# Choice of the weight unit whose low-part split runs on GpSimd in the expert stage

A Trainium2 kernel in raw Bass, reviewed for correctness before it was run.

## The reference

~~~python
import jax, jax.numpy as jnp
from jax import lax
import numpy as np
D_MODEL = 1024
BATCH = 1
SEQ = 1024
DEPTH = 1
CHUNK = 64
Q_BLOCK = 2 * CHUNK
N_META = 16
HEAD_DIM = 64
MIX_WIDTH = D_MODEL
ATTN_WIDTH = MIX_WIDTH // 2
CONV_WIDTH = MIX_WIDTH - ATTN_WIDTH
N_ATTN_HEADS = ATTN_WIDTH // HEAD_DIM
N_MIX_GROUPS = MIX_WIDTH // HEAD_DIM
CONV_K = 3
SPLIT_SIZES = (ATTN_WIDTH, ATTN_WIDTH, ATTN_WIDTH, N_ATTN_HEADS, CONV_WIDTH, CONV_WIDTH, CONV_WIDTH)
IN_WIDTH = sum(SPLIT_SIZES)
N_GROUPS = 4
EXPERTS_PER_GROUP = 8
N_EXPERTS = N_GROUPS * EXPERTS_PER_GROUP
TOP_K = 2
D_EXPERT = D_MODEL // 2
MOE_BLOCK = 128
EPS = 1e-6
kernel_name = "hymba_fox_shortconv_hmoe_block"
def rmsnorm(x, g):
    xf = x.astype(jnp.float32)
    y = xf * lax.rsqrt(jnp.mean(xf * xf, axis=-1, keepdims=True) + EPS)
    return (y * g.astype(jnp.float32)).astype(x.dtype)
def forgetting_attention(q, k, v, f_logit):
    bsz, L, H, hd = q.shape
    Lp = -(-L // Q_BLOCK) * Q_BLOCK
    pad = Lp - L
    q = jnp.pad(q, ((0, 0), (0, pad), (0, 0), (0, 0)))
    k = jnp.pad(k, ((0, 0), (0, pad), (0, 0), (0, 0)))
    v = jnp.pad(v, ((0, 0), (0, pad), (0, 0), (0, 0)))
    log_f = jnp.pad(jax.nn.log_sigmoid(f_logit.astype(jnp.float32)), ((0, 0), (0, pad), (0, 0)))
    cum = jnp.cumsum(log_f, axis=1).transpose(0, 2, 1)
    pos = jnp.arange(Lp)
    nb = Lp // Q_BLOCK
    qb = q.reshape(bsz, nb, Q_BLOCK, H, hd).transpose(1, 0, 3, 2, 4)
    cqb = cum.reshape(bsz, H, nb, Q_BLOCK).transpose(2, 0, 1, 3)
    pb = pos.reshape(nb, Q_BLOCK)
    scale = HEAD_DIM ** -0.5
    def block(args):
        qi, ci, pi = args
        s = jnp.einsum('bhqd,bkhd->bhqk', qi, k, preferred_element_type=jnp.float32) * scale
        s = s + ci[..., None] - cum[:, :, None, :]
        s = jnp.where(pos[None, :] <= pi[:, None], s, -jnp.inf)
        p = jax.nn.softmax(s, axis=-1)
        return jnp.einsum('bhqk,bkhd->bqhd', p.astype(v.dtype), v)
    o = lax.map(block, (qb, cqb, pb))
    return o.transpose(1, 0, 2, 3, 4).reshape(bsz, Lp, H, hd)[:, :L]
def short_gated_conv(xc, b_gate, c_gate, w):
    u = c_gate * xc
    L = u.shape[1]
    up = jnp.pad(u, ((0, 0), (CONV_K - 1, 0), (0, 0)))
    z = sum(up[:, i:i + L] * w[i].astype(u.dtype) for i in range(CONV_K))
    return b_gate * z
def hierarchical_moe(h, w_rg, b_rg, w_re, b_re, w_gate, w_up, w_down):
    n_tok, d = h.shape
    g_prob = jax.nn.softmax((h @ w_rg).astype(jnp.float32) + b_rg.astype(jnp.float32), axis=-1)
    g_idx = jnp.argmax(g_prob, axis=-1)
    g_w = jnp.max(g_prob, axis=-1)
    e_logits = ((h @ w_re).astype(jnp.float32) + b_re.astype(jnp.float32)).reshape(n_tok, N_GROUPS, EXPERTS_PER_GROUP)
    e_logits = jnp.take_along_axis(e_logits, g_idx[:, None, None], axis=1)[:, 0]
    top_p, top_i = lax.top_k(jax.nn.softmax(e_logits, axis=-1), TOP_K)
    top_p = top_p / jnp.sum(top_p, axis=-1, keepdims=True)
    weights = g_w[:, None] * top_p
    expert = g_idx[:, None] * EXPERTS_PER_GROUP + top_i
    n_asg = n_tok * TOP_K
    flat_e = expert.reshape(-1)
    flat_tok = jnp.repeat(jnp.arange(n_tok), TOP_K)
    flat_w = weights.reshape(-1)
    order = jnp.argsort(flat_e)
    se, stok, sw = flat_e[order], flat_tok[order], flat_w[order]
    counts = jnp.bincount(flat_e, length=N_EXPERTS)
    starts = jnp.cumsum(counts) - counts
    padded = (counts + MOE_BLOCK - 1) // MOE_BLOCK * MOE_BLOCK
    pad_end = jnp.cumsum(padded)
    pad_start = pad_end - padded
    dest = pad_start[se] + (jnp.arange(n_asg) - starts[se])
    n_blocks = -(-n_asg // MOE_BLOCK) + N_EXPERTS
    rows = n_blocks * MOE_BLOCK
    xbuf = jnp.zeros((rows, d), h.dtype).at[dest].set(h[stok])
    blk_e = jnp.minimum(jnp.searchsorted(pad_end, jnp.arange(n_blocks) * MOE_BLOCK, side='right'), N_EXPERTS - 1)
    def expert_block(args):
        xb, e = args
        return (jax.nn.silu(xb @ w_gate[e]) * (xb @ w_up[e])) @ w_down[e]
    ybuf = lax.map(expert_block, (xbuf.reshape(n_blocks, MOE_BLOCK, d), blk_e)).reshape(rows, d)
    y = ybuf[dest] * sw[:, None].astype(h.dtype)
    return jax.ops.segment_sum(y, stok, num_segments=n_tok)
def setup_inputs(seed: int = 0) -> dict:
    key = jax.random.key(seed)
    ks = jax.random.split(key, 20)
    f32 = jnp.float32
    nrm = lambda k, shape, scale: jax.random.normal(k, shape, f32) * scale
    return {
        'x': nrm(ks[0], (BATCH, SEQ, D_MODEL), 1.0),
        'meta_tokens': nrm(ks[1], (N_META, D_MODEL), 1.0),
        'attn_norm': 1.0 + nrm(ks[2], (DEPTH, D_MODEL), 0.02),
        'w_in': nrm(ks[3], (DEPTH, D_MODEL, IN_WIDTH), D_MODEL ** -0.5),
        'b_forget': jax.random.uniform(ks[4], (DEPTH, N_ATTN_HEADS), f32, 1.0, 4.0),
        'conv_w': nrm(ks[5], (DEPTH, CONV_K, CONV_WIDTH), CONV_K ** -0.5),
        'mix_norm': 1.0 + nrm(ks[6], (DEPTH, MIX_WIDTH), 0.02),
        'w_out': nrm(ks[7], (DEPTH, MIX_WIDTH, D_MODEL), MIX_WIDTH ** -0.5),
        'ffn_norm': 1.0 + nrm(ks[8], (DEPTH, D_MODEL), 0.02),
        'w_router_group': nrm(ks[9], (DEPTH, D_MODEL, N_GROUPS), D_MODEL ** -0.5),
        'b_router_group': nrm(ks[10], (DEPTH, N_GROUPS), 0.01),
        'w_router_expert': nrm(ks[11], (DEPTH, D_MODEL, N_EXPERTS), D_MODEL ** -0.5),
        'b_router_expert': nrm(ks[12], (DEPTH, N_EXPERTS), 0.01),
        'w_gate': nrm(ks[13], (DEPTH, N_EXPERTS, D_MODEL, D_EXPERT), D_MODEL ** -0.5),
        'w_up': nrm(ks[14], (DEPTH, N_EXPERTS, D_MODEL, D_EXPERT), D_MODEL ** -0.5),
        'w_down': nrm(ks[15], (DEPTH, N_EXPERTS, D_EXPERT, D_MODEL), D_EXPERT ** -0.5),
        'final_norm': 1.0 + nrm(ks[16], (D_MODEL,), 0.02),
    }
def reference(x, meta_tokens, attn_norm, w_in, b_forget, conv_w, mix_norm, w_out, ffn_norm,
              w_router_group, b_router_group, w_router_expert, b_router_expert,
              w_gate, w_up, w_down, final_norm):
    bsz = x.shape[0]
    meta = jnp.broadcast_to(meta_tokens[None].astype(x.dtype), (bsz, N_META, D_MODEL))
    h = jnp.concatenate([meta, x], axis=1)
    L = h.shape[1]
    split_at = [int(s) for s in np.cumsum(SPLIT_SIZES)[:-1]]
    for l in range(DEPTH):
        z = rmsnorm(h, attn_norm[l])
        q, k, v, f_logit, xc, b_gate, c_gate = jnp.split(z @ w_in[l], split_at, axis=-1)
        f_logit = f_logit.astype(jnp.float32) + b_forget[l].astype(jnp.float32)
        heads = (bsz, L, N_ATTN_HEADS, HEAD_DIM)
        attn = forgetting_attention(q.reshape(heads), k.reshape(heads), v.reshape(heads), f_logit)
        attn = attn.reshape(bsz, L, ATTN_WIDTH)
        conv = short_gated_conv(xc, b_gate, c_gate, conv_w[l])
        mixed = jnp.concatenate([attn, conv.astype(attn.dtype)], axis=-1)
        mixed = rmsnorm(mixed.reshape(bsz, L, N_MIX_GROUPS, HEAD_DIM),
                        mix_norm[l].reshape(N_MIX_GROUPS, HEAD_DIM)).reshape(bsz, L, MIX_WIDTH)
        h = h + mixed @ w_out[l]
        z = rmsnorm(h, ffn_norm[l]).reshape(bsz * L, D_MODEL)
        ffn = hierarchical_moe(z, w_router_group[l], b_router_group[l], w_router_expert[l],
                               b_router_expert[l], w_gate[l], w_up[l], w_down[l])
        h = h + ffn.reshape(bsz, L, D_MODEL)
    out = rmsnorm(h, final_norm)
    return out[:, N_META:]
_drawn_inputs = setup_inputs
def setup_inputs(seed=0):
    import zlib
    import numpy as np
    out = dict(_drawn_inputs(seed))
    spreads = {}
    factors = {'ffn_norm': 3.03, 'b_router_group': 6.559, 'b_router_expert': 6.368, 'final_norm': 2.858}
    for name, (base, spread) in spreads.items():
        noise = np.random.default_rng([zlib.crc32(name.encode()), seed]).standard_normal(out[name].shape)
        drawn = base * np.exp(spread * noise) if base else spread * noise
        out[name] = __import__('jax').numpy.asarray(drawn.astype(out[name].dtype))
    for name, factor in factors.items():
        out[name] = (out[name] * factor).astype(out[name].dtype)
    return out
~~~

## The kernel before

This version passed the check below.

Parts that the change does not touch are left out, as marked.

~~~python
import concourse.bass as bass
from concourse import mybir
from contextlib import ExitStack, contextmanager
F32 = mybir.dt.float32
F32R = mybir.dt.float32r
BF16 = mybir.dt.bfloat16
I32 = mybir.dt.int32
U32 = mybir.dt.uint32
ACT = mybir.ActivationFunctionType
ALU = mybir.AluOpType
AX = mybir.AxisListType
P = 128
SEQ, META, D = 1024, 16, 1024
L = SEQ + META
NT = SEQ // P
KD = D // P
HEADS, HD = 8, 64
PAIRS = HEADS // 2
AW, CW = 512, 512
Q0, K0, V0, F0, X0, B0, C0 = 0, 512, 1024, 1536, 1544, 2056, 2568
NG, EPG, NE, DE = 4, 8, 32, 512
EPS = 1e-6
NEG = -1e30
LN_AND_EXP = "natural_log_exp_and_others"
BLK = 96
OVB = 2 * SEQ // BLK // 2 * 2 + 2
NBLK = NE + OVB
UNITS, UNIT = 6, 2048
RING = 4
NB_LESS = SEQ // BLK
BANK = 512
CH = 348
LP = 3 * CH
CHUNKS = [(b * CH, CH) for b in range(3)]
# ... lines 35 to 49 left out
class Core:
    def __init__(self, nc):
        self.nc = nc
    def sem(self, name):
        return self.sems.enter_context(self.nc.semaphore(name))
# ... lines 55 to 67 left out
    def sb(self, ctx, name, shape, dt):
        return ctx.enter_context(self.nc.sbuf_tensor(name, shape, dt))
    def ps(self, ctx, name, shape, dt=F32):
        return ctx.enter_context(self.nc.psum_tensor(name, shape, dt))
# ... lines 72 to 101 left out
def norm_and_transpose(c, nc, x, meta_tokens, attn_norm):
    with ExitStack() as ctx:
# ... lines 104 to 115 left out
        ROUNDS = NT // 2
# ... lines 117 to 213 left out
PASSES = 3 * KD
# ... lines 215 to 230 left out
def mixers(c, nc, w_in, b_forget, conv_w):
    GR = [tile_groups(i) for i in range(NT)] * 2
    STEPS = 2 * NT
    before = [sum(len(g) for g in GR[:s]) for s in range(STEPS + 1)]
    NGR = before[-1]
    NPV = STEPS // 2
    TAPS = 3
    FT = CW // P
    assert FT == PAIRS
    WT = 6
    NEXT = WT
    filler = {5 * t + a: (3 + t, 5 * a, min(5 * a + 5, PASSES)) for t in range(3) for a in range(5)}
    filler.update({STEPS - 1: (NEXT, 0, 5), STEPS: (NEXT, 5, 12), STEPS + 1: (NEXT, 12, PASSES)})
    with ExitStack() as ctx:
# ... lines 245 to 268 left out
        F = {n: c.sem("f_" + n) for n in ("w_in", "w_hi", "w_lo", "multiplied", "y_done", "mag_done", "exp_done",
# ... lines 270 to 278 left out
        S = {n: c.sem("a_" + n) for n in names}
# ... lines 280 to 288 left out
        OUTS = [halves, banks(s3), banks(pj), banks(pj), banks(pj), halves, halves]
        COLS = [q_cols, CHUNKS, CHUNKS, CHUNKS, CHUNKS, q_cols, q_cols]
# ... lines 291 to 692 left out
def output_projection(c, nc, x, w_out, ffn_norm, w_rg, b_rg, w_re, b_re):
    NR = NG + NE
    SLOTS = 4
    with ExitStack() as ctx:
# ... lines 697 to 712 left out
        S = {n: c.sem("o_" + n) for n in ("w_hi", "w_lo", "m_hi", "m_lo", "multiplied", "h2_done", "squared", "z2_done",
# ... lines 714 to 722 left out
        ROUNDS = NT // 2
# ... lines 724 to 851 left out
                    pe.wait_ge(S["t_copied"], i * 2 + (n + 2))
                    pe.wait_ge(S["logits_out"], i * 2 + (n + 1))
                    for k in range(KD):
                        mm = nc.tensor.matmul(pl[:, n * P:n * P + NR], z2t[n][:, k * P:(k + 1) * P], wr[:, k, :],
                                              start=k == 0, stop=k == KD - 1)
                    mm.then_inc(S["logits"], 1)
                pe.sem_inc(S["t_copied"], 1)
                pe.sem_inc(S["logits_out"], 1)
                pe.wait_ge(S["m_lo"], 1)
                for k in range(KD):
                    pe.wait_ge(S["w_lo"], k + 1)
                    for b in range(2):
                        mm = product(0, k, b)
                mm.then_inc(S["multiplied"], 1)
                with pe.Fori(0, ROUNDS - 1) as i:
                    for n in range(2):
                        step(i, n, True)
                step(ROUNDS - 1, 0, True)
                step(ROUNDS - 1, 1, False)
def route(c, nc, w_gate, w_up, w_down):
    with ExitStack() as ctx:
        f = lambda name, shape, dt=F32: c.sb(ctx, "r_" + name, shape, dt)
        iota_i = f("iota_i", [P, NE], I32)
        iota_e = f("iota_e", [P, NE])
        lane_i, lane = f("lane_i", [P, 1], I32), f("lane", [P, 1])
        row_i, row_f = f("row_i", [P, BLK], I32), f("row_f", [P, BLK])
        block_i, block_f = f("block_i", [P, NBLK + 1], I32), f("block_f", [P, NBLK + 1])
        limits_i, limits = f("limits_i", [P, NB_LESS], I32), f("limits", [P, NB_LESS])
        gmax, gsum, gw, gi = (f(n, [P, NT]) for n in ("gmax", "gsum", "gw", "gi"))
        gd, geq, goh, pen = (f(n, [P, NT, NG]) for n in ("gd", "geq", "goh", "pen"))
        masked = [f(f"masked{j}", [P, NT, NE]) for j in range(2)]
        eq = f("eq", [P, NT, NE])
        hot = [f(f"hot{j}", [P, NT, NE]) for j in range(2)]
        both = f("both", [P, NT, NE], BF16)
        emax = [f(f"emax{j}", [P, NT]) for j in range(2)]
        eidx = f("eidx", [P, 2, NT])
        ediff, eexp, eden = (f(n, [P, NT]) for n in ("ediff", "eexp", "eden"))
        rank = f("rank", [P, NT, NE])
        run = f("run", [P, NT + 1, NE])
        over = f("over", [P, NE, NB_LESS])
        nov, ovend, ovstart, onee = (f(n, [P, NE]) for n in ("nov", "ovend", "ovstart", "onee"))
        pick = f("pick", [P, NT, NE])
        r2, ovs, full, isov, shift, blk, row, slot = (
            f(n, [P, 2, NT]) for n in ("r2", "ovs", "full", "isov", "shift", "blk", "row", "slot"))
        passes = f("passes", [P, 2 * NT, NB_LESS])
        in_row = f("in_row", [P, 2 * NT, BLK], BF16)
        in_block = f("in_block", [P, 2 * NT, NBLK + 1])
        token_lane = f("token_lane", [P, 2 * NT, NBLK + 1], BF16)
        token_tile = f("token_tile", [P, 2 * NT, NBLK + 1], BF16)
        lanes = f("lanes", [BLK, NBLK + 1])
        ovcmp = f("ovcmp", [P, OVB, NE])
        ove_f = f("ove_f", [P, OVB])
        pairs_f = f("pairs_f", [P, 1])
        p_in = c.ps(ctx, "r_in", [P, BANK])
        p_tot = c.ps(ctx, "r_tot", [P, BANK])
        p_lane = c.ps(ctx, "r_p_lane", [P, BANK])
        p_tile = c.ps(ctx, "r_p_tile", [P, BANK])
        S = {n: c.sem("r_" + n) for n in ("made", "g_ready", "g_exp", "e_ready", "e_exp", "marked", "counted", "placed",
                                          "collected", "w_hi", "w_lo", "own")}
        tile4 = lambda ap: ap.rearrange("p t (g e) -> p t g e", e=EPG)
        with nc.Block() as block:
            @block.gpsimd
            def _(pool):
                nc.gpsimd.iota(iota_i[:], pattern=[[1, NE]], base=0, channel_multiplier=0)
                nc.gpsimd.iota(limits_i[:], pattern=[[BLK, NB_LESS]], base=BLK, channel_multiplier=0)
                nc.gpsimd.iota(row_i[:], pattern=[[1, BLK]], base=0, channel_multiplier=0)
                nc.gpsimd.iota(block_i[:], pattern=[[1, NBLK + 1]], base=0, channel_multiplier=0)
                nc.gpsimd.iota(lane_i[:], pattern=[[0, 1]], base=0, channel_multiplier=1).then_inc(S["made"], 1)
                for j in range(RING):
                    pool.wait_ge(S["w_hi"], j + 1)
                    nc.gpsimd.tensor_tensor(c.wl[j][:], c.raw[j][:], c.wh[j][:].bitcast(F32),
                                            ALU.subtract).then_inc(S["w_lo"], 1)
            @block.sync
            def _(sp):
                for e, j in [(0, j) for j in range(UNITS)] + [(1, j) for j in range(RING)]:
                    if e == 1:
                        sp.wait_ge(S["w_lo"], j + 1)
                    to, src = unit(c.raw[j], j, e, w_gate, w_up, w_down)
                    sp.dma_start(to, src).then_inc(c.raw_in[j], 16)
            @block.scalar
            def _(act):
                def high(j):
                    act.wait_ge(c.raw_in[j], 16)
                    nc.scalar.activation(c.wh[j][:], c.raw[j][:], ACT.Copy).then_inc(S["w_hi"], 1)
                act.wait_ge(S["g_ready"], 1)
                nc.scalar.activation(gd[:], gd[:], ACT.Exp).then_inc(S["g_exp"], 1)
                high(0)
                high(1)
                act.wait_ge(S["e_ready"], 1)
                nc.scalar.activation(eexp[:], ediff[:], ACT.Exp).then_inc(S["e_exp"], 1)
                for j in range(2, RING):
                    high(j)
            @block.tensor
            def _(pe):
                pe.wait_ge(S["marked"], 1)
                nc.tensor.matmul(p_in[:, 0:NT * NE], c.tri[:], both[:].rearrange("p t e -> p (t e)"), start=True, stop=True)
                nc.tensor.matmul(p_tot[:, 0:NT * NE], c.ones_bf[:], both[:].rearrange("p t e -> p (t e)"), start=True,
                                 stop=True).then_inc(S["counted"], 1)
                pe.wait_ge(S["placed"], 1)
                for out, values in ((p_lane, token_lane), (p_tile, token_tile)):
                    for n in range(2 * NT):
                        mm = nc.tensor.matmul(out[0:BLK, 0:NBLK + 1], in_row[:, n, :], values[:, n, :], start=n == 0,
                                              stop=n == 2 * NT - 1)
                mm.then_inc(S["collected"], 1)
            @block.vector
            def _(dve):
                link = Chain(dve, S["own"]).link
                V = nc.vector
                dve.wait_ge(S["made"], 1)
                link(V.tensor_copy(iota_e[:], iota_i[:]))
                for as_float, ints in ((limits, limits_i), (row_f, row_i), (block_f, block_i), (lane, lane_i)):
                    link(V.tensor_copy(as_float[:], ints[:]))
                lg, le = c.logits[:, :, 0:NG], c.logits[:, :, NG:NG + NE]
                wide = lambda ap, n: ap.rearrange("p (t o) -> p t o", o=1).to_broadcast([P, NT, n])
                ids = lambda n: iota_e[:, 0:n].rearrange("p (o e) -> p o e", o=1).to_broadcast([P, NT, n])
                def first_of_max(values, top, eq, index, hot, n):
                    link(V.tensor_reduce(top, values, AX.X, ALU.max))
                    link(V.tensor_tensor(eq, values, wide(top, n), ALU.is_equal))
                    link(V.tensor_scalar(eq, eq, -float(n), float(n), ALU.mult, ALU.add))
                    link(V.tensor_tensor(eq, eq, ids(n), ALU.add))
                    link(V.tensor_reduce(index, eq, AX.X, ALU.min))
                    link(V.tensor_tensor(hot, ids(n), wide(index, n), ALU.is_equal))
                first_of_max(lg, gmax[:], geq[:], gi[:], goh[:], NG)
                V.tensor_tensor(gd[:], lg, wide(gmax[:], NG), ALU.subtract).then_inc(S["g_ready"], 1)
                link(V.tensor_scalar(pen[:], goh[:], -NEG, NEG, ALU.mult, ALU.add))
                link(V.tensor_tensor(tile4(masked[0][:]), tile4(le), pen[:].rearrange("p t (g o) -> p t g o", o=1)
                                     .to_broadcast([P, NT, NG, EPG]), ALU.add))
                first_of_max(masked[0][:], emax[0][:], eq[:], eidx[:, 0, :], hot[0][:], NE)
                link(V.scalar_tensor_tensor(out=masked[1][:], in0=hot[0][:], scalar=2 * NEG, in1=masked[0][:],
                                            op0=ALU.mult, op1=ALU.add))
                first_of_max(masked[1][:], emax[1][:], eq[:], eidx[:, 1, :], hot[1][:], NE)
                V.tensor_tensor(ediff[:], emax[1][:], emax[0][:], ALU.subtract).then_inc(S["e_ready"], 1)
                V.tensor_tensor(both[:], hot[0][:], hot[1][:], ALU.add).then_inc(S["marked"], 1)
                dve.wait_ge(S["g_exp"], 1)
                link(V.tensor_reduce(gsum[:], gd[:], AX.X, ALU.add))
                link(V.reciprocal(gw[:], gsum[:]))
                dve.wait_ge(S["e_exp"], 1)
                link(V.tensor_scalar(eden[:], eexp[:], 1.0, None, ALU.add))
                link(V.reciprocal(eden[:], eden[:]))
                link(V.tensor_tensor(c.weight[:, 0:NT], gw[:], eden[:], ALU.mult))
                link(V.tensor_tensor(c.weight[:, NT:2 * NT], c.weight[:, 0:NT], eexp[:], ALU.mult))
                dve.wait_ge(S["counted"], 1)
                link(V.memset(run[:, 0, :], 0.0))
                for t in range(NT):
                    link(V.tensor_tensor(run[:, t + 1, :], run[:, t, :], p_tot[:, t * NE:(t + 1) * NE], ALU.add))
                link(V.tensor_tensor(rank[:], run[:, 0:NT, :], p_in[:, 0:NT * NE].rearrange("p (t e) -> p t e", e=NE), ALU.add))
                link(V.tensor_tensor(over[:], run[:, NT, :].rearrange("p (e o) -> p e o", o=1).to_broadcast([P, NE, NB_LESS]),
                                     limits[:].rearrange("p (o b) -> p o b", o=1).to_broadcast([P, NE, NB_LESS]), ALU.is_gt))
                link(V.tensor_reduce(nov[:], over[:], AX.X, ALU.add))
                link(V.memset(onee[:], 1.0))
                link(V.tensor_tensor_scan(ovend[:], onee[:], nov[:], 0.0, ALU.mult, ALU.add))
                link(V.tensor_tensor(ovstart[:], ovend[:], nov[:], ALU.subtract))
                for j in range(2):
                    link(V.tensor_tensor(pick[:], hot[j][:], rank[:], ALU.mult))
                    link(V.tensor_reduce(r2[:, j, :], pick[:], AX.X, ALU.add))
                    link(V.tensor_tensor(pick[:], hot[j][:], ovstart[:].rearrange("p (o e) -> p o e", o=1)
                                         .to_broadcast([P, NT, NE]), ALU.mult))
                    link(V.tensor_reduce(ovs[:, j, :], pick[:], AX.X, ALU.add))
                spread = lambda ap, n: ap.rearrange("p (a o) -> p a o", o=1).to_broadcast([P, 2 * NT, n])
                along = lambda ap, n: ap.rearrange("p (o b) -> p o b", o=1).to_broadcast([P, 2 * NT, n])
                flat = lambda ap: ap.rearrange("p j t -> p (j t)")
                link(V.tensor_tensor(passes[:], spread(flat(r2[:]), NB_LESS), along(limits[:], NB_LESS), ALU.is_ge))
                link(V.tensor_reduce(flat(full[:]), passes[:], AX.X, ALU.add))
                link(V.tensor_scalar(isov[:], full[:], 1.0, None, ALU.is_ge))
                link(V.tensor_tensor(shift[:], ovs[:], eidx[:], ALU.subtract))
                link(V.tensor_tensor(shift[:], shift[:], full[:], ALU.add))
                link(V.tensor_scalar(shift[:], shift[:], float(NE - 1), None, ALU.add))
                link(V.tensor_tensor(shift[:], shift[:], isov[:], ALU.mult))
                link(V.tensor_tensor(blk[:], eidx[:], shift[:], ALU.add))
                link(V.scalar_tensor_tensor(out=row[:], in0=full[:], scalar=-float(BLK), in1=r2[:], op0=ALU.mult, op1=ALU.add))
                link(V.tensor_tensor(in_row[:], along(row_f[:], BLK), spread(flat(row[:]), BLK), ALU.is_equal))
                link(V.tensor_tensor(in_block[:], along(block_f[:], NBLK + 1), spread(flat(blk[:]), NBLK + 1), ALU.is_equal))
                link(V.tensor_scalar(token_lane[:], in_block[:], lane[:, 0:1], None, ALU.mult))
                tiles = iota_e[:, 0:NT].rearrange("p (o t z) -> p o t z", o=1, z=1).to_broadcast([P, 2, NT, NBLK + 1])
                V.tensor_tensor(token_tile[:].rearrange("p (j t) b -> p j t b", j=2),
                                in_block[:].rearrange("p (j t) b -> p j t b", j=2), tiles, ALU.mult).then_inc(S["placed"], 1)
                link(V.scalar_tensor_tensor(out=slot[:], in0=blk[:], scalar=float(BLK), in1=row[:], op0=ALU.mult, op1=ALU.add))
                link(V.tensor_copy(c.slot_of[:].rearrange("p (j t) -> p j t", j=2), slot[:]))
                link(V.tensor_tensor(ovcmp[:], ovend[:].rearrange("p (o e) -> p o e", o=1).to_broadcast([P, OVB, NE]),
                                     iota_e[:, 0:OVB].rearrange("p (b o) -> p b o", o=1).to_broadcast([P, OVB, NE]), ALU.is_le))
                link(V.tensor_reduce(ove_f[:], ovcmp[:], AX.X, ALU.add))
                link(V.tensor_scalar(ove_f[:], ove_f[:], float(NE - 1), None, ALU.min))
                link(V.tensor_copy(c.over_expert[:, 0:OVB], ove_f[0:1, :]))
                link(V.tensor_scalar(pairs_f[:], ovend[:, NE - 1:NE], 1.0, 0.5, ALU.add, ALU.mult))
                link(V.tensor_tensor(ovcmp[:, 0, 0:OVB // 2 + 1], pairs_f[:, 0:1].to_broadcast([P, OVB // 2 + 1]),
                                     iota_e[:, 1:OVB // 2 + 2], ALU.is_ge))
                link(V.tensor_reduce(pairs_f[:], ovcmp[:, 0, 0:OVB // 2 + 1], AX.X, ALU.add))
                link(V.tensor_copy(c.over_expert[:, OVB:OVB + 1], pairs_f[0:1, :]))
                dve.wait_ge(S["collected"], 1)
                link(V.tensor_copy(lanes[:], p_lane[0:BLK, 0:NBLK + 1]))
                link(V.scalar_tensor_tensor(out=c.row_tokens[:], in0=p_tile[0:BLK, 0:NBLK + 1], scalar=float(P),
                                            in1=lanes[:], op0=ALU.mult, op1=ALU.add))
def unit(raw, j, e, w_gate, w_up, w_down):
    if j < 4:
        n, part = DE, (w_gate, w_up)[j // 2][0, bass.ds(e, 1), (j % 2) * D // 2:(j % 2 + 1) * D // 2, :]
    else:
        n, part = D, w_down[0, bass.ds(e, 1), (j % 2) * DE // 2:(j % 2 + 1) * DE // 2, :]
    return raw[:].rearrange("p (k n) -> p k n", n=n), part.rearrange("o (k p) n -> p (o k) n", p=P)
def experts(c, nc, tag, pairs, block0, w_gate, w_up, w_down):
    dynamic = pairs is None
    ON_POOL = 4
    BY_DVE = [j for j in range(UNITS) if j != ON_POOL]
    ND = len(BY_DVE)
    raw, wh, wl = c.raw, c.wh, c.wl
    with ExitStack() as ctx:
        xg = [c.sb(ctx, f"{tag}_xg{s}", [BLK, D], F32) for s in range(2)]
        xh = [c.sb(ctx, f"{tag}_xh{s}", [P, KD * BLK], F32R) for s in range(2)]
        xl = [c.sb(ctx, f"{tag}_xl{s}", [P, KD * BLK], F32R) for s in range(2)]
        ids = [c.sb(ctx, f"{tag}_ids{s}", [BLK, 1], I32) for s in range(2)]
        act_g = c.sb(ctx, tag + "_act_g", [BLK, DE], F32)
        hid = c.sb(ctx, tag + "_hid", [BLK, DE], F32)
        hh = c.sb(ctx, tag + "_hh", [P, DE // P * BLK], F32R)
        hl = c.sb(ctx, tag + "_hl", [P, DE // P * BLK], F32R)
        ys = [c.sb(ctx, f"{tag}_ys{s}", [BLK, D], F32) for s in range(2)]
        pg = c.ps(ctx, tag + "_pg", [BLK, BANK])
        pu = c.ps(ctx, tag + "_pu", [BLK, BANK])
        px = c.ps(ctx, tag + "_px", [P, D])
        phid = c.ps(ctx, tag + "_phid", [P, BANK])
        py = c.ps(ctx, tag + "_py", [BLK, D])
        S = {n: c.sem(f"{tag}_{n}") for n in ("w_hi", "lo_dve", "lo_pool", "unit_used", "x_turned", "x_hi", "x_lo",
                                              "silu_done", "h_done", "h_turned", "h_hi", "h_lo",
                                              "y_copied", "ids_ready", "passed")}
        raw_in = [c.sem(f"{tag}_raw_in{j}") for j in range(UNITS)] if dynamic else c.raw_in
        gathered = [c.sem(f"{tag}_gathered{s}") for s in range(2)]
        stored = [c.sem(f"{tag}_stored{s}") for s in range(2)]
        def tiles4(ap):
            return ap.rearrange("p (b n) -> p b n", n=4 * BLK)
        def banks4(ap):
            return ap.rearrange("p (b n) -> p b n", n=BANK)[:, :, 0:4 * BLK]
        def rounds(eng, body, last=None):
            if not dynamic:
                body(0, True)
                with eng.Fori(1, pairs) as i:
                    body(i, False)
                if last:
                    last(pairs)
                return
            n = eng.value_load(c.over_expert[0:1, OVB:OVB + 1], min_val=0, max_val=OVB // 2)
            with eng.If(n > 0):
                body(0, True)
                with eng.If(n > 1):
                    with eng.Fori(1, n) as i:
                        body(i, False)
                with eng.Else():
                    eng.nop()
                if last:
                    last(n)
            with eng.Else():
                eng.nop()
        def done(N):
            return [N * ND + (ND + 1 + BY_DVE.index(j)) if j != ON_POOL else N + 2 for j in range(UNITS)]
        def products(N, j):
            return N * UNITS + (RING + j + 1)
        GATE, UP, DOWN = 1, 3, 5
        def early(first, u, j):
            return first and not dynamic and u == 0 and j < RING
        def lo_sem(j):
            return S["lo_pool"] if j == ON_POOL else S["lo_dve"]
        with nc.Block() as block:
            @block.sync
            def _(sp):
                def load(i, first):
                    for u in range(2):
                        N = i * 2 + u
                        if dynamic:
                            e = sp.value_load(c.over_expert[0:1, bass.ds(N, 1)], min_val=0, max_val=NE - 1)
                        else:
                            e = N
                        for j in range(UNITS):
                            if first and not dynamic and N * UNITS + j < UNITS + RING:
                                continue
                            sp.wait_ge(lo_sem(j), N * ND + (1 + BY_DVE.index(j)) if j != ON_POOL else N + 1)
                            to, src = unit(raw[j], j, e, w_gate, w_up, w_down)
                            sp.dma_start(to, src).then_inc(raw_in[j], 16)
                rounds(sp, load)
            @block.gpsimd
            def _(pool):
                pool.sem_inc(S["lo_pool"], 1)
                def gather(slot, column, n):
                    nc.gpsimd.tensor_copy(ids[slot][:], c.row_tokens[:, column]).then_inc(S["ids_ready"], 1)
                    wait_apart(pool, S["ids_ready"], n, S["passed"])
                    nc.gpsimd.indirect_dma_start(out=xg[slot][:], out_offset=None, in_=c.z2rows[:, :],
                                                 in_offset=bass.IndirectOffsetOnAxis(ap=ids[slot][:, 0:1], axis=0)
                                                 ).then_inc(gathered[slot], 16)
                def body(i, first):
                    for u in range(2):
                        N = i * 2 + u
                        if first and u == 0:
                            gather(0, slice(block0, block0 + 1), 1)
                        pool.wait_ge(S["x_turned"], N + 1)
                        gather(1 - u, bass.ds(N + (block0 + 1), 1), N + 2)
                        j = ON_POOL
                        s = (UNITS * u + j) % RING
                        pool.wait_ge(S["w_hi"], N * UNITS + (j + 1))
                        nc.gpsimd.tensor_tensor(wl[s][:], raw[j][:], wh[s][:].bitcast(F32),
                                                ALU.subtract).then_inc(S["lo_pool"], 1)
                def last(n):
                    pool.wait_ge(gathered[0], n * 16 + 16)
                rounds(pool, body, last)
            @block.scalar
            def _(act):
                def high(N, u, j, first):
                    s = (UNITS * u + j) % RING
                    if early(first, u, j):
                        return
                    act.wait_ge(raw_in[j], N * 16 + 16)
                    act.wait_ge(S["unit_used"], N * UNITS + (j + 1))
                    nc.scalar.activation(wh[s][:], raw[j][:], ACT.Copy).then_inc(S["w_hi"], 1)
                def x_high(k, slot):
                    act.wait_ge(S["x_turned"], k + 2)
                    if not (isinstance(k, int) and k < 2):
                        act.wait_ge(S["unit_used"], products(k - 2, UP))
                    nc.scalar.activation(tiles4(xh[slot][:]), banks4(px[:]), ACT.Copy).then_inc(S["x_hi"], 1)
                def y_out(i, u, N):
                    act.wait_ge(S["unit_used"], products(N, DOWN))
                    act.wait_ge(stored[u], i * 16 + 16)
                    nc.scalar.activation(ys[u][:], py[:], ACT.Copy).then_inc(S["y_copied"], 1)
                    act.wait_ge(S["y_copied"], N + 2)
                    act.dma_start(c.yrows[bass.ds(N * BLK + block0 * BLK, BLK), :], ys[u][:]).then_inc(stored[u], 16)
                def body(i, first):
                    for u in range(2):
                        N = i * 2 + u
                        high(N, u, 0, first)
                        high(N, u, 1, first)
                        if first and u == 0:
                            x_high(0, 0)
                        if not (first and u == 0):
                            y_out(i - (1 - u), 1 - u, N - 1)
                        for j in (2, 3, 4):
                            high(N, u, j, first)
                        act.wait_ge(S["unit_used"], products(N, GATE))
                        act.wait_ge(S["h_done"], N + 1)
                        nc.scalar.activation(act_g[:], pg[:], ACT.Silu).then_inc(S["silu_done"], 1)
                        high(N, u, 5, first)
                        x_high(N + 1, 1 - u)
                        act.wait_ge(S["h_turned"], N + 2)
                        act.wait_ge(S["unit_used"], products(N, -1))
                        nc.scalar.activation(hh[:], phid[:, 0:DE // P * BLK], ACT.Copy).then_inc(S["h_hi"], 1)
                def last(n):
                    y_out(n - 1, 1, n * 2 - 1)
                    for u in range(2):
                        wait_apart(act, stored[u], n * 16 + 16, S["passed"])
                rounds(act, body, last)
            @block.vector
            def _(dve):
                if dynamic:
                    dve.sem_inc(S["lo_dve"], ND)
                else:
                    dve.sem_inc(S["lo_dve"], ND + RING)
                    dve.sem_inc(S["w_hi"], RING)
                dve.sem_inc(S["x_lo"], 1)
                dve.sem_inc(S["h_done"], 1)
                dve.sem_inc(S["h_lo"], 1)
                for u in range(2):
                    dve.sem_inc(stored[u], 16)
                dve.sem_inc(S["y_copied"], 1)
                def low(N, u, j, first):
                    s = (UNITS * u + j) % RING
                    if early(first, u, j):
                        return
                    dve.wait_ge(S["w_hi"], N * UNITS + (j + 1))
                    nc.vector.tensor_tensor(wl[s][:], raw[j][:], wh[s][:].bitcast(F32), ALU.subtract).then_inc(S["lo_dve"], 1)
                def x_low(k, slot):
                    dve.wait_ge(S["x_hi"], k + 1)
                    nc.vector.tensor_tensor(tiles4(xl[slot][:]), banks4(px[:]), tiles4(xh[slot][:]).bitcast(F32),
                                            ALU.subtract).then_inc(S["x_lo"], 1)
                def body(i, first):
                    for u in range(2):
                        N = i * 2 + u
                        for j in BY_DVE:
                            low(N, u, j, first)
                            if first and u == 0 and j == 1:
                                x_low(0, 0)
                        dve.wait_ge(S["silu_done"], N + 1)
                        dve.wait_ge(S["unit_used"], products(N, UP))
                        dve.wait_ge(S["h_turned"], N + 1)
                        nc.vector.tensor_tensor(hid[:], act_g[:], pu[:], ALU.mult).then_inc(S["h_done"], 1)
                        x_low(N + 1, 1 - u)
                        dve.wait_ge(S["h_hi"], N + 1)
                        nc.vector.tensor_tensor(hl[:], phid[:, 0:DE // P * BLK], hh[:].bitcast(F32), ALU.subtract).then_inc(S["h_lo"], 1)
                rounds(dve, body)
            @block.tensor
            def _(pe):
                pe.sem_inc(S["unit_used"], RING)
                pe.sem_inc(S["x_turned"], 1)
                pe.sem_inc(S["h_turned"], 1)
                def turn_x(k, slot, arrived):
                    pe.wait_ge(gathered[slot], arrived)
                    pe.wait_ge(S["x_lo"], k + 1)
                    for t in range(KD):
                        at = t // 4 * BANK + t % 4 * BLK
                        mm = nc.tensor.transpose(px[:, at:at + BLK], xg[slot][:, t * P:(t + 1) * P], c.ident[0:BLK, 0:BLK])
                    mm.then_inc(S["x_turned"], 1)
                def body(i, first):
                    for u in range(2):
                        N = i * 2 + u
                        if first and u == 0:
                            turn_x(0, 0, 16)
                        ready = done(N)
                        pe.wait_ge(S["x_lo"], N + 2)
                        pe.wait_ge(S["h_done"], N + 1)
# ... lines 1253 to 1282 left out
def combine(c, nc, final_norm, out):
    U = 4
    with ExitStack() as ctx:
# ... lines 1286 to 1291 left out
        S = {n: c.sem("e_" + n) for n in ("gain_in", "ids_ready", "summed", "rooted", "done", "own", "own_a", "passed")}
# ... lines 1293 to 1359 left out
def program(nc, x, meta_tokens, attn_norm, w_in, b_forget, conv_w, mix_norm, w_out, ffn_norm, w_router_group,
            b_router_group, w_router_expert, b_router_expert, w_gate, w_up, w_down, final_norm, out, debug=None):
    with ExitStack() as ctx:
# ... lines 1363 to 1372 left out
        c.negcum = nc.dram_tensor("negcum", [HEADS, L], F32, kind="Internal").ap()
# ... lines 1374 to 1387 left out
        c.z2rows = nc.dram_tensor("z2rows", [SEQ, D], F32, kind="Internal").ap()
        c.yrows = nc.dram_tensor("yrows", [NBLK * BLK, D], F32, kind="Internal").ap()
# ... lines 1390 to 1397 left out
        with ExitStack() as wctx:
            c.raw = [c.sb(wctx, f"raw{j}", [P, UNIT], F32) for j in range(UNITS)]
            c.wh, c.wl = ([c.sb(wctx, f"{n}{s}", [P, UNIT], F32R) for s in range(RING)] for n in ("wh", "wl"))
            c.raw_in = [wctx.enter_context(nc.semaphore(f"first_raw_in{j}")) for j in range(UNITS)]
# ... lines 1402 to 1409 left out
def dump(c, nc, out, src, n=KD):
    s = nc.alloc_semaphore(name="dump")
# ... lines 1412 to 1416 left out
_INS = ["x", "meta_tokens", "attn_norm", "w_in", "b_forget", "conv_w", "mix_norm", "w_out", "ffn_norm", "w_router_group",
        "b_router_group", "w_router_expert", "b_router_expert", "w_gate", "w_up", "w_down", "final_norm"]
def kernel(**inputs):
# ... lines 1420 to 1425 left out
    for name in _INS:
        a = _np.ascontiguousarray(inputs[name])
        arrays[f"in_{name}_dram"] = a
        args.append(nc.dram_tensor(f"in_{name}_dram", a.shape, _mybir.dt.from_np(a.dtype), kind="ExternalInput").ap())
    out = nc.dram_tensor("out_0_dram", (1, SEQ, D), F32, kind="ExternalOutput").ap()
# ... lines 1431 to 1434 left out
~~~

## The change

Each expert's weights arrive as six units, and each unit is split into a float32r high part on ScalarE and a low part that is the difference. Five of the low parts are computed on VectorE and one on GpSimd to share the load. The change gives GpSimd unit 1 instead of unit 4, so that it works near the start of each expert. The lists and counts derived from `ON_POOL` and `BY_DVE` are meant to follow.

~~~diff
--- before.py
+++ after.py
@@ -1048,9 +1048,9 @@
         n, part = D, w_down[0, bass.ds(e, 1), (j % 2) * DE // 2:(j % 2 + 1) * DE // 2, :]
     return raw[:].rearrange("p (k n) -> p k n", n=n), part.rearrange("o (k p) n -> p (o k) n", p=P)
 def experts(c, nc, tag, pairs, block0, w_gate, w_up, w_down):
     dynamic = pairs is None
-    ON_POOL = 4
+    ON_POOL = 1
     BY_DVE = [j for j in range(UNITS) if j != ON_POOL]
     ND = len(BY_DVE)
     raw, wh, wl = c.raw, c.wh, c.wl
     with ExitStack() as ctx:
~~~

## The check

The check is the build for the chip, then a run in the instruction-level simulator with its race detector on. The run must end, and the outputs must be finite and agree with the reference within bounds. The ways it can end:

A. it passes
B. a data race: two accesses to the same memory (SBUF, PSUM or DRAM) that nothing orders, a PSUM bank conflict among them
C. a semaphore race: a wait that different increments can meet, or an increment or clear that is not ordered with a wait and can change what the wait sees
D. deadlock or hang: instructions wait on each other for ever, whether the build finds the cycle, the simulator stops, or the run times out
E. NaN or inf turns up in an output or on the way
F. wrong values: finite, but they differ from the reference by more than the check allows
G. a read of memory that was never written or still holds another tile's data, or an access out of bounds
H. the build refuses the kernel: no space, an operand or instruction that the hardware rules do not allow, or a check of the builder such as low-precision accumulation
I. the chip stops the program with an error

## The review, before the run

The new constants give `BY_DVE = [0, 2, 3, 4, 5]` and `ND = 5`. `done`, `lo_sem` and the SP waits index through them. What remains includes everything that assumed the GpSimd unit lies outside the prefetched units 0..3 (`j < RING`).

**Hand-over from `route` (static call).**
- `route` already splits units 0..3 of expert 0 into `wh[0..3]` and `wl[0..3]`.
- After each `w_lo`, its SP reloads `raw[0..3]` with expert 1.
- `experts` skips this finished work with `early(first, u, j)` in `high` and `low`. The GpSimd body has no such test. With unit 4 it needed none.

**GpSimd, N=0, j=1.**
- `pool.wait_ge(S["w_hi"], N * UNITS + (j + 1))` asks for 2. `dve.sem_inc(S["w_hi"], RING)` has already supplied 4.
- Pool then computes `wl[1] = raw[1] - wh[1]`. `raw[1]` is the target of the expert 1 DMA started in `route`.
- Nothing on this path waits for `raw_in[1] >= 32`. The first such wait is ScalarE's at N=1 (`N * 16 + 16`).
- The DMA write and the Pool read are therefore unordered. The Trainium skill's DMA page says that only the full completion count shows the data has landed. A barrier between engines does not replace that wait.
- Even if the data has landed, the result is expert 1's raw minus expert 0's high. It overwrites a correct `wl[1]`.

**`lo_dve` pre-increment.**
- `dve.sem_inc(S["lo_dve"], ND + RING)` gives 9. Only three early units (0, 2, 3) now belong to VectorE, so the right value is 8. The semaphore runs one ahead for the whole static phase.
- SP, N=1, j=4 waits for `5 + (1 + 3) = 9`, which is met at once. The reload of `raw[4]` with expert 1 starts before ScalarE and VectorE have read expert 0's unit 4. It is also unordered with the first DMA into `raw[4]`, since nobody has yet waited on `raw_in[4]`.
- SP, N=1, j=5 waits for 10, which is met by the low part of unit 4. `raw[5]` is overwritten while unit 5 of expert 0 is still needed.
- `done(0)` for j=4 is `5 + 1 + 3 = 9`, also met at the start. By this wait alone, TensorE could take slot 0 for unit 4 while ScalarE writes `wh[0]` or VectorE writes `wl[0]`.
- Two DMAs can now be outstanding on `raw_in[4]` before ScalarE's wait for 16. That is a semaphore hazard as well, but ScalarE reaches this wait only after `x_high(0, 0)`, which needs a gather and the transposes. Pool's read of `raw[1]` comes after only two gather issues.

**Checked and sound.**
- `lo_pool` starts at 1 and gains 1 per N. `done` asks for N+2, and the SP reload of unit 1 at N=2 asks for 3. These agree.
- Dynamic call: `early` is always false and the pre-increment is `ND`, so its counts are right for unit 1.
- Slots: unit 1 uses slot 1 for u=0 and slot 3 for u=1. After the first trip, ScalarE's `unit_used` wait before `wh[s]` protects `wl[s]` through `w_hi`.
- `w_hi`: VectorE adds 4 before its `x_lo` increment. ScalarE's first increment follows `x_high(0)`, which depends on `x_lo`, so the threshold of 2 has one source.
- Deadlock: Pool's wait on unit 1 depends on ScalarE's second step, which comes before the later x and hidden steps. No cycle appears from that wait, and the wrong count only releases waits early.
- Shapes, dtypes and space are unchanged. GpSimd still touches only SBUF, and every byte it reads was written or is being written.

**Least trusted place:** the unguarded Pool subtract at N=0, together with `ND + RING`. Without a race report, expert 0's rows would by these two alone be wrong but finite. With the detector on, an unordered access to `raw` should be reported first.

A 3%, B 76%, C 11%, D 2%, E 1%, F 5%, G 1%, H 1%, I 0%.

Forecast: B

## The result

The version failed with a data race.

~~~text
RaceCondition: Single-core race (core 0)
WRITE(raw4) without proper synchronization with prior op WRITE(raw4) that updates first_raw_in4 to 16, but this WRITE only waited on first_raw_in4 >= 0. Both are SDMA packets (numbered per (queue, engine) ring, over the whole run, in the order their producers registered them): prior is packets on HWDGE queue of SP (qSPDynamicHW) engines 0,1,2,3,4,5,6,7,8,9,10,11,12,13,14,15 (#100 on engine 0); current is packets on HWDGE queue of SP (qSPDynamicHW) engines 0,1,2,3,4,5,6,7,8,9,10,11,12,13,14,15 (#106 on engine 0): same ring (engine 0), but no packet from #100 up to (not including) #106 carries D [cut]
Prior Instruction I-3203 :  SP DMACopy out=[dt.float32@raw4_set:[[2048, 128], [1024, 2], [1, 1024]]] in=[dt.float32@in_w_down_dram_set:[[1024, 128], [131072, 2], [1, 1024]]] queue=qSPDynamicHW mode=Copy oob_is_err=True cce_op=AluOpType.bypass single_packet=False ant_dge_precooked=True  update:S[first_raw_in4]+=16
Current Instruction I-3481 :  SP DMACopy wait:S[m_lo_dve]>=9 out=[dt.float32@raw4_set:[[2048, 128], [1024, 2], [1, 1024]]] in=[dt.float32@in_w_down_dram_set+524288:[[1024, 128], [131072, 2], [1, 1024]]] queue=qSPDynamicHW mode=Copy oob_is_err=True cce_op=AluOpType.bypass single_packet=False ant_dge_precooked=True  update:S[first_raw_in4]+=16
~~~

## The repair

A later version passed the same check. Against the failing version:

~~~diff
--- before.py
+++ after.py
@@ -1043,19 +1043,19 @@
                                             in1=lanes[:], op0=ALU.mult, op1=ALU.add))
 def unit(raw, j, e, w_gate, w_up, w_down):
     if j < 4:
         n, part = DE, (w_gate, w_up)[j // 2][0, bass.ds(e, 1), (j % 2) * D // 2:(j % 2 + 1) * D // 2, :]
     else:
         n, part = D, w_down[0, bass.ds(e, 1), (j % 2) * DE // 2:(j % 2 + 1) * DE // 2, :]
     return raw[:].rearrange("p (k n) -> p k n", n=n), part.rearrange("o (k p) n -> p (o k) n", p=P)
 def experts(c, nc, tag, pairs, block0, w_gate, w_up, w_down):
     dynamic = pairs is None
-    ON_POOL = 1
+    ON_POOL = 4
     BY_DVE = [j for j in range(UNITS) if j != ON_POOL]
     ND = len(BY_DVE)
     raw, wh, wl = c.raw, c.wh, c.wl
     with ExitStack() as ctx:
         xg = [c.sb(ctx, f"{tag}_xg{s}", [BLK, D], F32) for s in range(2)]
         xh = [c.sb(ctx, f"{tag}_xh{s}", [P, KD * BLK], F32R) for s in range(2)]
         xl = [c.sb(ctx, f"{tag}_xl{s}", [P, KD * BLK], F32R) for s in range(2)]
         ids = [c.sb(ctx, f"{tag}_ids{s}", [BLK, 1], I32) for s in range(2)]
         act_g = c.sb(ctx, tag + "_act_g", [BLK, DE], F32)
@@ -1167,23 +1167,24 @@
                     act.wait_ge(stored[u], i * 16 + 16)
                     nc.scalar.activation(ys[u][:], py[:], ACT.Copy).then_inc(S["y_copied"], 1)
                     act.wait_ge(S["y_copied"], N + 2)
                     act.dma_start(c.yrows[bass.ds(N * BLK + block0 * BLK, BLK), :], ys[u][:]).then_inc(stored[u], 16)
                 def body(i, first):
                     for u in range(2):
                         N = i * 2 + u
                         high(N, u, 0, first)
                         high(N, u, 1, first)
+                        high(N, u, 2, first)
                         if first and u == 0:
                             x_high(0, 0)
                         if not (first and u == 0):
                             y_out(i - (1 - u), 1 - u, N - 1)
-                        for j in (2, 3, 4):
+                        for j in (3, 4):
                             high(N, u, j, first)
                         act.wait_ge(S["unit_used"], products(N, GATE))
                         act.wait_ge(S["h_done"], N + 1)
                         nc.scalar.activation(act_g[:], pg[:], ACT.Silu).then_inc(S["silu_done"], 1)
                         high(N, u, 5, first)
                         x_high(N + 1, 1 - u)
                         act.wait_ge(S["h_turned"], N + 2)
                         act.wait_ge(S["unit_used"], products(N, -1))
                         nc.scalar.activation(hh[:], phid[:, 0:DE // P * BLK], ACT.Copy).then_inc(S["h_hi"], 1)
~~~

## Which parts matter

Each of these was run through the same check:

- only the part of the repair at lines 1052 to 1052 (from `ON_POOL = 1`) of the failing version: passed the check
- only the part of the repair at lines 1176 to 1176 (from `if first and u == 0:`) of the failing version: failed with a data race, as before
- only the part of the repair at lines 1180 to 1180 (from `for j in (2, 3, 4):`) of the failing version: failed with a data race, as before

## Why

The cause is `ON_POOL = 1` in `experts`. The static call still carries a hand-written count that is right only when the GpSimd unit lies outside the four units already split in `route`.

**What `route` leaves behind.** Its SP issues units 0 to 5 of expert 0. It then reloads `raw[0]` to `raw[3]` with expert 1, each after `sp.wait_ge(S["w_lo"], j + 1)`. Its ScalarE loop `for j in range(2, RING)` and the two calls before it wait on `c.raw_in[0]` to `c.raw_in[3]` only. Nothing in `route` waits for the DMA into `raw[4]`.

**The count.** The static phase starts with `dve.sem_inc(S["lo_dve"], ND + RING)`, which is 5 + 4 = 9. `RING` stands for early units whose low part VectorE would have made.
- With `ON_POOL = 4`, `BY_DVE` is `[0, 1, 2, 3, 5]`. All four early units are in it, so 9 is right.
- With `ON_POOL = 1`, `BY_DVE` is `[0, 2, 3, 4, 5]`. Only three early units are in it, so 8 would be right.

**The event.** In `load(0, True)` the SP skips every unit with `N * UNITS + j < UNITS + RING`, that is, below 10. At N=0 the value is at most 5. At N=1, units 0 to 3 give 6 to 9. The first DMA the SP issues in this phase is therefore unit 4 of N=1.

Its wait is `N * ND + (1 + BY_DVE.index(j))` = 5 + 1 + 3 = 9. The initial increment meets it before VectorE has made the low part of expert 0's unit 4. This is the message's `wait:S[m_lo_dve]>=9`.

The source offset `+524288` is 512 × 1024, one expert of `w_down`. The prior write has no offset, so it is expert 0's unit 4 from `route`. Its `first_raw_in4` had not been waited for, directly or through another semaphore, hence `only waited on first_raw_in4 >= 0`. Between #100 and #106 the code issues five DMAs: unit 5 and the four reloads. That fits one number per DMA.

With a start of 8, the ninth increment would be VectorE's `low` for unit 4. That follows ScalarE's `high`, which waits for `raw_in[4]` to reach 16.

**The repair.** `ON_POOL = 4` alone passes the check. It moves unit 4 back to `lo_pool`: the SP waits for `N + 1` = 2, and `lo_pool` starts at 1, so Pool's own subtract of expert 0's unit 4 must come first. It also makes `ND + RING` true again. This cures the order and does not merely quiet the report.

The moved `high(N, u, 2, first)` and the loop `for j in (3, 4):` together change only ScalarE's order. Each of these two parts alone failed as before, and `ON_POOL = 4` alone passes, so neither is needed for the repair.

**What is not settled.** The change has a second defect by the code. The Pool body has no `early` test, so at N=0 it would compute `wl[1]` from a `raw[1]` already being reloaded with expert 1. The report shows only the first race, so no run above shows this one by itself. Keeping unit 1 on GpSimd would need at least the following, not run: an `early` skip in the Pool body, one more initial `lo_pool` increment in the static call, and `ND + RING - 1` for `lo_dve`.

## On a chip

Yes, by the code: the SP may start expert 1's unit 4 into `raw[4]` before ScalarE and VectorE have read expert 0's. The Trainium skill's DMA page adds that two DMAs on one queue are not ordered without a wait on the completion semaphore, and that two in flight on one semaphore can satisfy a count before the first has fully landed. No chip run is shown.

## The review in hindsight

The forecast of B was right, and one step of the review matches the report: "SP, N=1, j=4 waits for `5 + (1 + 3) = 9`, which is met at once", followed by the remark that the reload is "unordered with the first DMA into `raw[4]`, since nobody has yet waited on `raw_in[4]`". Comparing `ND + RING` with the number of early units actually in `BY_DVE` gave the off-by-one exactly.

The review left open which of its races the tool would meet first. Its least trusted place named the unguarded Pool subtract together with `ND + RING`, and an earlier bullet noted that Pool's read of `raw[1]` "comes after only two gather issues". The tool stopped at the write into `raw[4]`, which `ND + RING` lets through. Counting the SP's `continue` over N=0 and N=1 would have shown that unit 4 of N=1 is the SP's first DMA in the static phase, with its wait met by the initial count and no other SP DMA of this phase before it. The Pool race remains a sound reading of the code, but no run above shows it by itself.

## What to carry to other kernels

When a constant moves a piece of work from one engine to another, recount every initial semaphore increment that stands for work done in an earlier phase; formulas that index through the constant may follow it, but a sum such as `ND + RING`, in which `ND` stays 5, does not. For a prefetched first trip, find the first instruction each engine really issues after its skips, and check whether the initial count alone meets its wait; where it does, the work that the wait stands for must really have been done before. A second DMA into the same bytes needs an order that proves the first DMA complete, here a wait that leads back to the first DMA's completion semaphore; sharing a queue with it is not enough.
